# A change to a kernel

A Trainium2 kernel in Tile. Each change is traced through the code before it is run; then its result is given, and at the end why.

## The inputs

From the reference program:

~~~python
D_MODEL = 1024
BATCH = 1
SEQ = 512
DEPTH = 2
EPS_RMS = 1e-6
EPS_LN = 1e-5
W_CONV = D_MODEL
CONV_K = 31
W_POOL = D_MODEL
POOL_WINDOWS = (2, 4, 8, 16)
POOL_GROUPS = len(POOL_WINDOWS)
POOL_GW = W_POOL // POOL_GROUPS
W_EVEN_IN = 3 * W_CONV + 2 * W_POOL
W_EVEN_MIX = W_CONV + W_POOL
LRU_HEADS = 12
LRU_HD = 128
W_LRU = LRU_HEADS * LRU_HD
LRU_CONV_K = 4
LRU_C = 8.0
N_EVEN = (DEPTH + 1) // 2
N_ODD = DEPTH // 2
N_A_LAYERS = DEPTH // 2
N_B_LAYERS = DEPTH - N_A_LAYERS
SSM_GROUP = 16
SSM_GROUPS = D_MODEL // SSM_GROUP
SSM_STATE = 64
SSM_CHUNK = 128
DT_MIN = 1e-3
DT_MAX = 1e-1
HEAD_DIM = 64
N_HEADS = D_MODEL // HEAD_DIM
N_KV_HEADS = N_HEADS // 4
GQA_GROUP = N_HEADS // N_KV_HEADS
WINDOW = 128
ATTN_BLOCK = 128
ROPE_THETA = 500000.0
ROT_DIM = HEAD_DIM // 4
D_FF = 4 * D_MODEL
PLE_DIM = 256
RMS_EPS = 1e-6
NEG_INF = -1e30
_drawn_inputs = setup_inputs
def setup_inputs(seed=0):
    out = dict(first_inputs(seed))
    for name, value in second_inputs(seed + 1).items():
        if name != "x":
            out[name + "_2"] = value
    return out
def setup_inputs(seed=0):
    import zlib
    import numpy as np
    out = dict(_drawn_inputs(seed))
    spreads = {}
    factors = {'norm_even': 4.147,
     'conv_a_b': 8.0,
     'ln_a_g': 8.0,
     'ln_a_b': 8.0,
     'pool_b': 8.0,
     'norm_odd': 6.184,
     'b_rg': 8.0,
     'b_ig': 8.0,
     'norm_mix_2': 6.611,
     'ssm_lambda_re_2': 64.0,
     'ssm_log_dt_2': 2.714,
     'ssm_b_re_2': 3.684,
     'ssm_b_im_2': 3.704,
     'ssm_c_re_2': 3.753,
     'ssm_c_im_2': 3.718,
     'kv_norm_2': 8.0,
     'attn_sinks_2': 24.665,
     'norm_ple_2': 8.0,
     'norm_final_2': 7.99}
    for name, (base, spread) in spreads.items():
        noise = np.random.default_rng([zlib.crc32(name.encode()), seed]).standard_normal(out[name].shape)
        drawn = base * np.exp(spread * noise) if base else spread * noise
        out[name] = __import__('jax').numpy.asarray(drawn.astype(out[name].dtype))
    for name, factor in factors.items():
        out[name] = (out[name] * factor).astype(out[name].dtype)
    return out
~~~

## The kernel

This version passes the check below. Parts that the changes do not touch are left out, as marked.

~~~python
from contextlib import ExitStack, contextmanager, nullcontext
import numpy as np
import concourse.bass as bass
import concourse.tile as tile
from concourse import mybir
F32 = mybir.dt.float32
F32R = mybir.dt.float32r
I32 = mybir.dt.int32
BF16 = mybir.dt.bfloat16
AF = mybir.ActivationFunctionType
ALU = mybir.AluOpType
PSUM = bass.MemoryType.PSUM
T = 512
D = 1024
KC = 31
def pack_w(w):
    k, n = w.shape
    return np.ascontiguousarray(w.reshape(k // 128, 128, n // 128, 128).transpose(2, 1, 0, 3)).reshape(n // 128, 128, k)
def group_w(w):
    n, p, k = w.shape
    c = 1024 // k
    return np.ascontiguousarray(w.reshape(n // c, c, p, k).transpose(0, 2, 1, 3)).reshape(n // c, p, 1024)
def cols(v):
    return np.ascontiguousarray(v.reshape(-1, 128).T)
class Vecs:
    def __init__(self):
        self.parts, self.at, self.n = [], {}, 0
    def add(self, name, a):
        self.at[name] = (self.n, a.shape[1])
        self.parts.append(a)
        self.n += a.shape[1]
    def array(self):
        return np.ascontiguousarray(np.concatenate(self.parts, axis=1))
PF = np.arange(1024).reshape(8, 8, 16).transpose(0, 2, 1).reshape(-1)
PT = np.arange(512).reshape(64, 8).T.reshape(-1)
QH = np.array([[(2 * kp) * 4 + i, (2 * kp + 1) * 4 + i] for kp in range(2) for i in range(4)]).reshape(-1)
QP = (QH[:, None] * 64 + np.arange(64)[None]).reshape(-1)
def gcols(v):
    return cols(v[PF])
def pair_n(a):
    r = a.reshape((32, 2, 64) + a.shape[2:])
    r = np.moveaxis(r, 0, 2)
    return np.ascontiguousarray(r).reshape((128, 32) + a.shape[2:])
def host_layout(i):
    f = {}
    f["xT"] = np.ascontiguousarray(i["x"][0].T[PF]).reshape(8, 128, T)
    f["w_in_even"] = pack_w(i["w_in_even"][0][PF])
    f["pool_w"] = group_w(np.stack([pack_w(i["pool_w"][0, g]) for g in range(4)]).reshape(8, 128, 256))
    f["w_out_even"] = pack_w(i["w_out_even"][0][:, PF])
    f["w_in_odd"] = pack_w(i["w_in_odd"][0][PF])
    f["w_rig"] = np.stack([i["w_rg"][0], i["w_ig"][0]], axis=2).reshape(12, 128, 256)
    f["w_out_odd"] = pack_w(i["w_out_odd"][0][:, PF])
    f["pT"] = np.stack([i["p_2"][0, 0][PT].T.reshape(2, 128, T), i["p_2"][1, 0].T.reshape(2, 128, T)])
    f["w_proj"] = np.stack([group_w(pack_w(i["w_ple_proj_2"][l][:, PF])) for l in range(2)])
    f["w_gate"] = np.stack([pack_w(i["w_ple_gate_2"][l][PF][:, PF]) for l in range(2)])
    f["w_up"] = np.stack([pack_w(i["w_up_2"][l][PF]) for l in range(2)])
    f["w_down"] = np.stack([pack_w(i["w_down_2"][l][:, PF]) for l in range(2)])
    g = i["ssm_w_glu_2"][0][PF]
    f["w_glu"] = pack_w(np.concatenate([g[:, :1024][:, PF], g[:, 1024:][:, PF]], axis=1))
    f["w_k"] = pack_w(i["w_k_2"][PF])
    f["w_v"] = np.ascontiguousarray(i["w_v_2"][PF].reshape(2, 4, 128, 256).transpose(0, 2, 1, 3)).reshape(2, 128, 1024)
    f["w_q"] = pack_w(i["w_q_2"][0][PF][:, QP])
    f["w_o"] = np.stack([group_w(pack_w(i["w_o_2"][0][QP[:512]][:, PF])), group_w(pack_w(i["w_o_2"][0][QP[512:]][:, PF]))])
    b = lambda n: pair_n(i[n][0]).reshape(128, 8, 64).transpose(1, 0, 2)
    c = lambda n: pair_n(i[n][0].transpose(0, 2, 1)).reshape(128, 8, 64).transpose(1, 0, 2)
    g = lambda a: np.repeat(a.reshape(32, 2, 1, 16), 64, axis=2).reshape(8, 4, 128, 16).transpose(0, 2, 1, 3).reshape(8, 128, 64)
    f["bc"] = np.ascontiguousarray(np.concatenate([b("ssm_b_re_2"), b("ssm_b_im_2"), c("ssm_c_re_2"), c("ssm_c_im_2"),
                                                   g(i["final_norm"]), g(i["norm_mix_2"][0])], axis=2))
    v = Vecs()
    v.add("g_even", gcols(i["norm_even"][0]))
    v.add("conv_a_w", np.ascontiguousarray(i["conv_a_w"][0].reshape(KC, 8, 128).transpose(2, 1, 0)).reshape(128, 8 * KC))
    v.add("conv_a_b", cols(i["conv_a_b"][0]))
    v.add("ln_g", cols(i["ln_a_g"][0]))
    v.add("ln_b", cols(i["ln_a_b"][0]))
    v.add("pool_b", cols(i["pool_b"][0]))
    v.add("pool_scale", cols(i["pool_scale"][0]))
    v.add("g_odd", gcols(i["norm_odd"][0]))
    v.add("conv_c_w", np.ascontiguousarray(i["conv_c_w"][0].reshape(4, 12, 128).transpose(2, 1, 0)).reshape(128, 48))
    v.add("conv_c_b", cols(i["conv_c_b"][0]))
    v.add("b_rg", cols(i["b_rg"][0]))
    v.add("b_ig", cols(i["b_ig"][0]))
    v.add("lam", cols(i["lru_lambda"][0]))
    v.add("log_dt", np.repeat(i["ssm_log_dt_2"][0].reshape(32, 2).T, 64, axis=0))
    v.add("lam_re", pair_n(i["ssm_lambda_re_2"][0]))
    v.add("lam_im", pair_n(i["ssm_lambda_im_2"][0]))
    v.add("d", cols(i["ssm_d_2"][0]))
    v.add("g_fin1", gcols(i["final_norm"]))
    v.add("g_fin1_d", cols(i["final_norm"]))
    v.add("g_mix0_d", cols(i["norm_mix_2"][0]))
    for l in range(2):
        v.add(f"g_mix{l}", gcols(i["norm_mix_2"][l]))
# ... lines 92 to 94 left out
    v.add("g_fin2", gcols(i["norm_final_2"]))
    v.add("sinks", np.repeat(i["attn_sinks_2"][0][QH].reshape(1, 16), 128, axis=0))
    f["vecs"] = v.array()
    c = Vecs()
    c.add("ident", np.eye(128, dtype=np.float32))
    fix = np.zeros((128, 30), np.float32)
    o = 0
    for w in (2, 4, 8, 16):
        fix[:, o:o + w] = w / np.minimum(np.arange(1, w + 1), w).astype(np.float32)
        o += w
    c.add("fix", fix)
    c.add("eye16", np.tile(np.eye(16, dtype=np.float32), (8, 1)))
    c.add("chunk", np.repeat(np.arange(64, dtype=np.float32)[None], 128, axis=0))
    c.add("half", np.repeat(np.repeat(np.eye(2, dtype=np.float32)[::-1], 64, axis=0), 16, axis=1))
    c.add("not0", np.repeat((np.arange(64) > 0).astype(np.float32)[None], 128, axis=0))
    f["consts"] = c.array()
    inv = np.float32(500000.0) ** (-np.arange(0, 16, 2, dtype=np.float32) / np.float32(16))
    ang = np.arange(T, dtype=np.float32)[None, :] * inv[:, None].astype(np.float32)
    cs, sn = np.cos(ang, dtype=np.float32), np.sin(ang, dtype=np.float32)
    ct, st = np.ones((2, 64, T), np.float32), np.zeros((2, 64, T), np.float32)
    ct[:, 0:8], ct[:, 8:16], st[:, 0:8], st[:, 8:16] = cs, cs, -sn, sn
    f["rope"] = np.stack([ct.reshape(128, T), st.reshape(128, T)])
    qi = np.arange(128)[:, None] + 128
    kj = np.arange(256)[None, :]
    band = (kj <= qi) & (qi - kj < 128)
    mask = np.where(band, 0.0, -1e30).astype(np.float32)
    first = np.where(kj <= qi - 128, 0.0, -1e30).astype(np.float32)
    f["mask"] = np.concatenate([mask, first], axis=1)
    return f, v.at, c.at
class Kern:
    LOOK = 3
    X0, X1, WARM, EARLY, EAGER = 0, (0, 1), 24, 0, 2
    SMALLP, BN = 3000, 0
    NACT, CACT = range(8), range(0, 8, 2)
    LNC, LNS = (6, 3), (7, 2)
    YA, LNP, SQB, TS = 3, 2, 3, (8, 0, 0)
    SQX, EPOS = (0, 2, 5), (0, 4)
    BOOST = 400
    on_pool = frozenset(range(107))
    def __init__(self, ctx, tc, I, O, vat, cat):
        self.tc, self.nc, self.I, self.O = tc, tc.nc, I, O
        self.vat, self.cat = vat, cat
        P = lambda name, bufs, **k: ctx.enter_context(tc.tile_pool(name=name, bufs=bufs, **k))
        self.p_const = P("const", 1)
        self.p_raw = P("raw", 2)
        self.p_hi = P("whi", 3)
        self.p_lo = P("wlo", 3)
        self.p_h = P("h", 10)
        self.p_xg = P("xg", 16)
        self.p_s = P("small", 4)
        self.ps_st = P("stats", 1, space=PSUM)
        self.dram = P("dram", 1, space=bass.MemoryType.DRAM)
        self.chunks, self.prepped, self.next_prep, self.next_get = [], {}, 0, 0
    _uid = 0
    def uid(self):
        Kern._uid += 1
        return Kern._uid
    @contextmanager
    def phase(self, sq=("sq", 2), accs=1, **banks):
        u = self.uid()
        with self.tc.tile_pool(name=f"ps{u}", bufs=1, space=PSUM, reuse_waits="tile") as self.ps:
            with self.tc.tile_pool(name=f"l{u}", bufs=1, reuse_waits="tile") as self.p_l:
                self.banks, self.sq, self.accs = banks, sq, accs
                yield
    def H(self, name="h"):
        return self.p_h.tile([128, T], F32, tag="h", name=name)
    p_m = None
    def L(self, tag, bufs=1, dt=F32, shape=(128, T)):
        p = self.p_m if self.p_m and tag in ("acc", "sq", "rs") else self.p_l
        return p.tile(list(shape), dt, tag=tag, name=tag, bufs=bufs)
    def X(self):
        return [self.p_xg.tile([128, T], F32R, tag="xg", name="xg") for _ in range(2)]
    def LR(self, tag, bufs):
        return [self.L(tag, bufs, F32R) for _ in range(2)]
    def bank(self, tag="mm"):
        if tag == "st":
            return self.ps_st.tile([128, T], F32, tag="st", name="st")
        return self.ps.tile([128, T], F32, tag=tag, name=tag, bufs=self.banks[tag])
    def V(self, name, j=0, n=1):
        o, w = self.vat[name]
        return self.vecs[:, o + j:o + j + n]
    def act(self, out, in_, func, scale=1.0, bias=0.0):
        self.nc.scalar.activation(out=out, in_=in_, func=func, scale=scale, bias=bias)
    def tt(self, out, a, b, op, eng=None):
        (eng or self.nc.vector).tensor_tensor(out=out, in0=a, in1=b, op=op)
    def mul(self, out, a, b, eng=None):
        self.tt(out, a, b, ALU.mult, eng)
    def add(self, out, a, b, eng=None):
        self.tt(out, a, b, ALU.add, eng)
    def sub(self, out, a, b, eng=None):
        self.tt(out, a, b, ALU.subtract, eng)
    def stt(self, out, a, s, b, op0, op1):
        self.nc.vector.scalar_tensor_tensor(out=out, in0=a, scalar=s, in1=b, op0=op0, op1=op1)
    def ts(self, out, a, s1, op0, s2=None, op1=None, eng=None):
        (eng or self.nc.vector).tensor_scalar(out=out, in0=a, scalar1=s1, scalar2=s2, op0=op0, **({} if op1 is None else {"op1": op1}))
    def after(self, engine=mybir.EngineType.PE):
        return self.tc.issue_after([i for i in self.nc.cur_bb.bb.instructions if i.engine == engine][-1])
    def later(self, n):
        return self.tc.high_priority(offset=-n)
    def queue_w(self, ap, kt, tag=None):
        self.chunks.append((ap, kt, tag))
    def prep(self, n, tags=None):
# ... lines 197 to 201 left out
        with self.tc.high_priority(offset=self.BOOST if n > 3 else 0):
            raw = self.p_raw.tile([128, 1024], F32, tag="raw", name="raw")
            nc.sync.dma_start(out=raw[:, :w], in_=ap)
            hi = self.L(*tags[0], F32R, (128, m)) if tags else self.p_hi.tile([128, 1024], F32R, tag="hi", name="hi")
            self.act(hi[:, :w], raw[:, :w], AF.Copy)
            lo = self.L(*tags[1], F32R, (128, m)) if tags else self.p_lo.tile([128, 1024], F32R, tag="lo", name="lo")
            self.sub(lo[:, :w], raw[:, :w], hi.bitcast(F32)[:, :w], nc.gpsimd if n in self.on_pool else None)
        self.prepped[n] = (hi, lo)
    def get_w(self):
        n = self.next_get
        self.next_get += 1
        while self.next_prep <= min(n + self.LOOK, len(self.chunks) - 1, self.hold - 1):
            self.prep(self.next_prep)
            self.next_prep += 1
        return self.prepped.pop(n)
    def mm3(self, out, w, wk, x, start, stop):
        hi, lo = w
        xh, xl = x
        sl = slice(wk * 128, wk * 128 + 128)
        mm = self.nc.tensor.matmul
        mm(out, hi[:, sl], xh, start=start, stop=False)
        mm(out, hi[:, sl], xl, start=False, stop=False)
        mm(out, lo[:, sl], xh, start=False, stop=stop)
    def split(self, x, tiles, g=None):
        hi, lo = tiles
        if g is None:
            self.act(hi, x, AF.Copy)
            self.sub(lo, x, hi.bitcast(F32))
        else:
            self.act(hi, x, AF.Copy, scale=g)
            self.stt(lo, x, g, hi.bitcast(F32), ALU.mult, ALU.subtract)
        return hi, lo
    def mtile(self, xs, tag="mm", o=None):
        o = self.bank(tag) if o is None else o
        w = self.get_w()
        for k, x in enumerate(xs):
            self.mm3(o, w, k, x, k == 0, k == len(xs) - 1)
        return o
    def square_sum(self, hs, g=None, eng=None):
        acc = self.L("acc", self.accs)
        first = None
        for k, h in enumerate(hs):
            q = self.L(*self.sq)
            if eng:
                self.mul(q, h, h, eng)
            else:
                self.act(q, h, AF.Square, scale=1.0 if g is None else self.V(g, k))
            if k == 0:
                first = q
# ... lines 251 to 253 left out
    def sums(self, hs, w):
        n = w.shape[-1]
        st = self.bank("st")
        for k, h in enumerate(hs):
            q = self.p_xg.tile([128, T], F32, tag="xg", name="sq")
            self.act(q, h, AF.Square)
            for b in range(4):
                self.nc.tensor.matmul(st[:, b * n:b * n + n], q[:, b * 128:b * 128 + 128], w[:, k], start=k + b == 0, stop=k == 7 and b == 3)
        return st[:, 0:4 * n]
    def columns(self, acc, st, o):
        with self.tc.high_priority(offset=1500):
            for b in range(4):
                self.nc.tensor.matmul(st[:, o + b:o + b + 1], acc[:, b * 128:b * 128 + 128], self.ones[:, 0:1], start=True, stop=True)
    def rsqrt_col(self, v):
        w = v.shape[-1]
        s = self.p_s.tile([128, 16], F32, tag="rs", name="rs_s")
        y, e = s[:, 0:w], s[:, w:2 * w]
        with self.tc.high_priority(offset=1500):
            self.ts(y.bitcast(I32), v.bitcast(I32), -0.5, ALU.mult, float(0x5F3759DF), ALU.add)
            for _ in range(3):
                self.stt(e, y, -0.5, y, ALU.mult, ALU.mult)
                self.mul(e, e, v)
                self.stt(y, e, 1.5, y, ALU.add, ALU.mult)
        return y
    def rms_col(self, acc, eps=1e-6, tag="st"):
        st = self.bank(tag)
        self.columns(acc, st, 0)
        v = self.p_s.tile([128, 4], F32, tag="v", name="v_s")
        with self.tc.high_priority(offset=1500):
            self.ts(v, st[:, 0:4], 1.0 / D, ALU.mult, eps, ALU.add)
        return self.rsqrt_col(v)
    def spread_bank(self, d, tag="st"):
        with self.tc.high_priority(offset=1500):
            bc = self.bank(tag)
            for b in range(4):
                self.nc.tensor.matmul(bc[:, 128 * b:128 * b + 128], d[:, b:b + 1].to_broadcast([128, 128]), self.ident, start=True, stop=True)
        return bc
    def spread(self, d, bufs=1, tag="st"):
        out = self.L("rs", bufs)
        self.act(out, self.spread_bank(d, tag), AF.Copy)
        return out
    def rstd(self, hs, tag="st"):
        return self.spread(self.rms_col(self.square_sum(hs), tag=tag), tag=tag)
    def consts(self):
        nc = self.nc
        self.vecs = self.p_const.tile([128, self.I["vecs"].shape[1]], F32, name="vecs")
        nc.sync.dma_start(out=self.vecs, in_=self.I["vecs"])
        ct = self.p_const.tile([128, self.I["consts"].shape[1]], F32, name="ctile")
        nc.scalar.dma_start(out=ct, in_=self.I["consts"])
        C = lambda n: ct[:, self.cat[n][0]:self.cat[n][0] + self.cat[n][1]]
        self.ident, self.fix, self.eye16, self.chunk, self.not0 = (C(n) for n in ("ident", "fix", "eye16", "chunk", "not0"))
        self.half = C("half")
        self.halfpi = self.p_const.tile([128, 1], F32, name="halfpi")
        nc.gpsimd.memset(self.halfpi, 1.5707963267948966)
        self.ones = self.p_const.tile([128, 128], F32, name="ones")
        nc.vector.memset(self.ones, 1.0)
        o = self.bank("st")
        for _ in range(self.WARM):
            nc.tensor.matmul(o[:, 0:128], self.ones, self.ones, start=True, stop=True)
        warm = self.p_const.tile([128, 1], F32, name="warm")
        self.act(warm, self.halfpi, AF.Silu)
        self.tab, self.U, self.acc12 = [], [], []
    def load_x(self, ps=None):
        h = []
        for k in range(8):
            if ps is not None and k == self.X0:
                ps += self.proj_in(1, "big", 16)
            t = self.H("h")
            self.nc.sync.dma_start(out=t, in_=self.I["xT"][k])
            h.append(t)
            for _ in range(self.X1.count(k)):
                self.prep(self.next_prep)
                self.next_prep += 1
        return h
    def even(self, h, behind_norm, extra, tables):
        nc = self.nc
        hw = self.L("hw", 1, F32, (128, 8 * KC))
        self.ts(hw, self.V("conv_a_w", 0, 8 * KC), 0.5, ALU.mult)
        xu, acc = [], None
        for k in range(8):
            q = self.L("b", 9)
            if k in self.SQX:
                self.mul(q, h[k], h[k], nc.gpsimd)
            else:
                self.act(q, h[k], AF.Square)
            xu.append(self.split(h[k], self.LR("big", 16), self.V("g_even", k)))
            if k == 0:
                acc = q
# ... lines 342 to 344 left out
        first = [self.bank() for _ in range(4)]
        ws = [self.get_w() for _ in range(2)]
        for k in range(8):
            for o, w in zip(first, ws):
                self.mm3(o, w, k, xu[k], k == 0, k == 7)
        def more(i, ks):
            for k in ks:
                with self.after():
                    self.mm3(first[i], ws[i], k, xu[k], k == 0, k == 7)
        ws += [self.get_w() for _ in range(2)]
        more(2, range(self.EPOS[0]))
        st = self.bank("st")
        with self.after():
            self.columns(acc, st, 0)
        v = self.p_s.tile([128, 4], F32, tag="v", name="v_s")
        with self.tc.high_priority(offset=1500):
            self.ts(v, st[:, 0:4], 1.0 / D, ALU.mult, 1e-6, ALU.add)
        if self.BN == 0:
            behind_norm()
# ... lines 364 to 366 left out
        more(2, range(self.EPOS[0], self.EPOS[1]))
        with self.after():
            rb = self.spread_bank(rc)
        rs = self.L("rs")
        with self.tc.high_priority(offset=1500):
            self.act(rs, rb, AF.Copy)
        more(2, range(self.EPOS[1], 8))
        more(3, range(8))
        xg = []
        for k in range(8):
            n = self.L("pl", 3)
            self.stt(n, h[k], self.V("g_even", k), rs, ALU.mult, ALU.mult)
            xg.append(self.split(n, self.X()))
        us = []
        for c in range(8):
            th = self.L("th", 2)
            u = self.L("b", 9)
            if c < self.EAGER:
                pv, pg = first[2 * c:2 * c + 2]
                self.mul(th, pg, rs)
                pg = th
                self.mul(u, pv, rs)
                pv = u
            else:
                pv = self.mtile(xg)
                pg = self.mtile(xg)
            self.act(th, pg, AF.Tanh, scale=0.5)
            self.stt(u, th, 1.0, pv, ALU.add, ALU.mult)
            us.append(u)
            if c == self.EAGER - 1:
                if self.BN == 2:
                    behind_norm()
                extra()
        csum = None
        with self.later(4000):
            for c in range(0, 8, 2):
                cs = (c, c + 1)
                ps = [self.bank("cv") for _ in cs]
                for j in range(KC - 2, -1, -1):
                    s = KC - 1 - j
                    for q, y in zip(cs, ps):
                        w = hw[:, q * KC + j:q * KC + j + 1]
                        if s == 1:
                            self.act(y[:, 1:], us[q][:, :T - 1], AF.Identity, scale=w, bias=self.V("conv_a_b", q))
                            self.act(y[:, 0:1], self.ones[:, 0:1], AF.Copy, scale=self.V("conv_a_b", q))
                        else:
                            self.stt(y[:, s:], us[q][:, :T - s], w, y[:, s:], ALU.mult, ALU.add)
                for q, y in zip(cs, ps):
                    self.stt(us[q], us[q], hw[:, q * KC + KC - 1:q * KC + KC], y, ALU.mult, ALU.add)
                    if q == 1:
                        csum = self.L("b", 9)
                        self.add(csum, us[0], us[1])
                    elif q > 1:
                        self.add(csum, csum, us[q])
        conv = us
        yb, ds = [], {}
        def pooled(g):
            w = 2 << g
            ds[g] = []
            for c in range(2):
                pb = self.mtile(xg)
                v = self.L("v", 2)
                self.act(v, pb, AF.Copy)
                cur, sh = v, 1
                while sh < w:
                    n = self.L("pl", 3)
                    nc.scalar.copy(out=n[:, :sh], in_=cur[:, :sh])
                    self.add(n[:, sh:], cur[:, sh:], cur[:, :T - sh])
                    cur, sh = n, sh * 2
                o = w - 2
                self.mul(cur[:, :w], cur[:, :w], self.fix[:, o:o + w])
                self.stt(v, cur, 1.0 / w, v, ALU.mult, ALU.subtract)
                ds[g].append(self.split(v, self.LR("d", 6)))
        pooled(0)
        for g in range(4):
# ... lines 442 to 444 left out
            for c in range(2):
                pg = self.mtile(xg)
                sg = self.L("gt", 3)
                self.act(sg, pg, AF.Silu)
                gates.append(sg)
            if g % 2 == 0:
                pw = self.get_w()
            for c in range(2):
                op = self.bank()
                for k in range(2):
                    self.mm3(op, pw, (g % 2) * 4 + c * 2 + k, ds[g][k], k == 0, k == 1)
                t = gates[c]
                self.stt(t, op, self.V("pool_b", 2 * g + c), t, ALU.add, ALU.mult)
                yb.append(self.split(t, self.LR("big", 16), self.V("pool_scale", 2 * g + c)))
        mu = self.bank("st")
        nc.tensor.matmul(mu, self.ones, csum, start=True, stop=True)
        qs = []
        for c in range(9):
            if c < 8:
                with self.after(mybir.EngineType.DVE) if c else nullcontext():
                    self.stt(conv[c], mu, -1.0 / D, conv[c], ALU.mult, ALU.add)
                q = self.L("sq", self.SQB)
                self.act(q, conv[c], AF.Square)
                qs.append(q)
            if c == 2:
                acc = self.L("acc")
            if c > 1:
                with self.after(mybir.EngineType.DVE):
                    self.add(acc, acc if c > 2 else qs[0], qs[c - 1])
        for m in range(8):
            o = self.mtile(yb)
            self.add(h[m], o, h[m])
        ga, ya = [], []
        for c in range(8):
            pg, w = self.bank(), self.get_w()
            for k in range(8):
                if (c, k) == self.LNC:
                    with self.after():
                        rc = self.rms_col(acc, 1e-5)
                    tables(1)
                if (c, k) == self.LNS:
                    with self.after():
                        lrs = self.spread(rc)
                with self.after() if self.LNC <= (c, k) <= self.LNS else nullcontext():
                    self.mm3(pg, w, k, xg[k], k == 0, k == 7)
            g = self.L("big", 16)
            self.act(g, pg, AF.Silu)
            ga.append(g)
        def normed(c):
            self.mul(conv[c], conv[c], lrs)
            self.act(conv[c], conv[c], AF.Silu, scale=self.V("ln_g", c), bias=self.V("ln_b", c))
        def gated(c):
            self.mul(conv[c], conv[c], ga[c])
        def halved(c):
            ya.append(self.split(conv[c], self.LR("big", 16)))
        for c in range(10 + self.LNP):
            for f, k in ((normed, c), (gated, c - self.LNP), (halved, c - self.LNP - 1)):
                if 0 <= k < 8:
                    with self.after(mybir.EngineType.DVE) if c else nullcontext():
                        f(k)
        tables(2)
        n = self.YA
        ws, os = [self.get_w() for _ in range(n)], [self.bank() for _ in range(n)]
        for k in range(8):
            for o, w in zip(os, ws):
                self.mm3(o, w, k, ya[k], k == 0, k == 7)
        for m in range(8):
            o = os[m] if m < n else self.mtile(ya)
            self.add(h[m], o, h[m])
        return h
    def queue_even(self):
        I = self.I
# ... lines 517 to 531 left out
    G, LAG, XR = 2, 3, 2
    ODD_MS = (range(0, 7), range(7, 8))
    LRU = 300
    def queue_odd(self):
        I = self.I
        for n in range(-self.LAG, 12):
            if n + self.LAG < 12:
                self.queue_w(I["w_in_odd"][n + self.LAG], 8)
            if n >= 0:
                self.queue_w(I["w_rig"][n], 2, "wr")
                self.queue_w(I["w_in_odd"][12 + n], 8)
        for ms in self.ODD_MS:
            for q in range(2):
                for m in ms:
                    self.queue_w(I["w_out_odd"][m][:, 768 * q:768 * q + 768], 6)
    def odd(self, h):
        nc = self.nc
        xg = [self.split(h[k], self.X(), self.V("g_odd", k)) for k in range(8)]
        acc = self.square_sum(h)
        rs = None
        ysp = []
        heads = {}
        G = self.G
        for n in range(-self.LAG, 12):
            if n + self.LAG < 12:
                n += self.LAG
                px = self.mtile(xg)
                if rs is None:
                    rs = self.spread(self.rms_col(acc))
                xr = self.L("xr", self.XR)
                self.mul(xr, px, rs)
                xc = self.L("xc", 2 + self.LAG)
                self.act(xc, xr, AF.Identity, scale=self.V("conv_c_w", 4 * n + 3), bias=self.V("conv_c_b", n))
                for j in range(3):
                    s = 3 - j
                    self.stt(xc[:, s:], xr[:, :T - s], self.V("conv_c_w", 4 * n + j), xc[:, s:], ALU.mult, ALU.add)
                heads[n] = xc, self.split(xc, self.LR("xs", 2 + 2 * self.LAG))
                n -= self.LAG
            if n < 0:
# ... lines 571 to 576 left out
            if n % G == 0:
                grp = [self.L(t, 2, F32, (128, G, T)) for t in ("x", "i", "gt")]
            x, i, gt = (t[:, n % G] for t in grp)
            self.act(x, pr, AF.Sigmoid, bias=self.V("b_rg", n))
            self.act(i, pi, AF.Sigmoid, bias=self.V("b_ig", n))
            self.ts(x, x, self.sp4[:, n:n + 1], ALU.mult, 0.0, ALU.add, eng=nc.gpsimd)
            self.mul(i, i, xc, nc.gpsimd)
            pg = self.mtile(xg, "yp")
            self.mul(gt, pg, rs)
            if n % G == G - 1:
                with self.later(self.LRU):
                    ysp += self.lru(*grp)
        out = [None] * 8
# ... lines 590 to 598 left out
        return out
    def lru(self, x, i, gt):
        nc = self.nc
        e, u = (self.L(t, 1, F32, (128, self.G, T)) for t in "eu")
        self.act(u, gt, AF.Tanh, scale=0.5)
        self.stt(gt, u, 1.0, gt, ALU.add, ALU.mult)
        self.act(u, x, AF.Tanh)
        self.act(e, x, AF.Exp, scale=-2.0)
        self.act(x, u, AF.Sqrt)
        self.ts(e, e, 0.5, ALU.mult, 0.5, ALU.add, eng=nc.gpsimd)
        self.stt(u, u, 1.0, e, ALU.add, ALU.mult)
        self.stt(u, u, 2.0, e, ALU.subtract, ALU.mult)
        self.stt(x, u, -2.0, x, ALU.mult, ALU.mult)
        self.mul(x, x, i)
        self.ts(u, u, -2.0, ALU.mult, -1.0, ALU.add, eng=nc.gpsimd)
        ys = []
        for k in range(self.G):
            y = e[:, k]
            nc.vector.tensor_tensor_scan(out=y, data0=u[:, k], data1=x[:, k], initial=0.0, op0=ALU.mult, op1=ALU.add)
            self.stt(y, y, 0.5, gt[:, k], ALU.mult, ALU.mult)
            ys.append(self.split(y, self.LR("y", 24)))
        return ys
    def odd_out(self, m, o, h):
        n = self.H("h3")
        v = lambda a: a.rearrange("p (c s) -> p s c", s=8)
        self.add(n.rearrange("p (s c) -> p s c", s=8), v(o), v(h))
        if len(self.tab):
            r = self.L("xc", 2 + self.LAG)
            self.act(r.rearrange("p (s c) -> p s c", s=8), n.rearrange("p (s c) -> p s c", s=8)[:, ::-1], AF.Copy)
            du = self.dram.tile([128, T], F32, name=f"du{m}")
            self.nc.gpsimd.dma_start(out=du.rearrange("(s h) (g c) -> h g s c", s=8, g=8).rearrange("h g s c -> (h g) s c"),
                                     in_=r.rearrange("p (s c) -> p s c", s=8))
            U = self.p_xg.tile([128, 8, 64], F32, tag="xg", name="U")
            self.nc.gpsimd.dma_start(out=U.rearrange("p g c -> p (g c)"), in_=du)
            self.U.append(U)
            for k, g in enumerate((1.0, self.V("g_fin1", m))):
                q = self.L(*(self.sq if m else ("acc", 2)))
                self.act(q, n, AF.Square, scale=g)
                if m == 0:
                    self.acc12.append(q)
# ... lines 639 to 641 left out
    def exp_small(self, x, w, P, out=None):
        nc = self.nc
        k, r, p = P("xs_k"), P("xs_r"), P("xs_p")
        self.ts(k, x, 1.4426950408889634, ALU.mult, 126.0, ALU.min)
        self.ts(k, k, -126.0, ALU.max, 12582912.0, ALU.add)
        self.ts(k, k, -12582912.0, ALU.add)
        self.stt(r, k, -0.693359375, x, ALU.mult, ALU.add)
        self.stt(r, k, 2.12194440054690583e-4, r, ALU.mult, ALU.add)
        self.ts(p, r, 1.0 / 5040, ALU.mult)
        for c in (1 / 720, 1 / 120, 1 / 24, 1 / 6, 0.5, 1.0):
            self.stt(p, p, c, r, ALU.add, ALU.mult)
        self.ts(k, k, 127.0, ALU.add, 8388608.0, ALU.mult)
        ki = P("xs_i", I32)
        nc.vector.tensor_copy(out=ki, in_=k)
# ... lines 656 to 658 left out
    def odd_vectors(self):
        P = lambda nm, dt=F32: self.L("sv_" + nm, 1, dt, (128, 12))
        lam = self.V("lam", 0, 12)
        na, u, s, z, p, q = P("na"), P("su"), P("ss"), P("sz"), P("sp"), P("sq")
        self.act(na, lam, AF.Abs)
        self.ts(na, na, -1.0, ALU.mult)
# ... lines 665 to 675 left out
        C = lambda nm, w: self.p_const.tile([128, w], F32, name=nm)
# ... lines 677 to 688 left out
        src = x
# ... lines 690 to 695 left out
    def table_small(self):
        nc = self.nc
        P = lambda n, dt=F32: self.L("ts_" + n, 1, dt, (128, 32))
# ... lines 699 to 704 left out
        th = P("th")
        self.mul(th, lim, dt)
        r = self.reduce_angle(th, 32, None, "sa")
        sn, cs, sh, ab = P("sn"), P("cs"), P("sh"), P("ab")
        with self.tc.high_priority(offset=1500):
# ... lines 710 to 747 left out
        m8, th8 = self.p_const.tile([128, 32], F32, name="m8"), P("th8")
# ... lines 749 to 755 left out
    SHARED, OWN, HOT, TLATE = 4, 8, 9000, 8000
    def tables(self, small):
        nc = self.nc
        Q = lambda n, w, bufs=1: self.L("tq_" + n, bufs, F32, (128, w))
# ... lines 760 to 769 left out
        for ft in range(8):
            eng = nc.gpsimd if ft < self.OWN else nc.vector
            eng2 = nc.gpsimd if ft < self.SHARED else nc.vector
            tS, tO, tM, tR = (self.dram.tile([p, w], F32, name=f"{n}{ft}")
# ... lines 774 to 785 left out
            for q in range(2):
# ... lines 787 to 813 left out
                F = lambda n, b=1: Q(n, 256, b).rearrange("p (a j h) -> p a j h", a=2, j=8)
                def cmul(out, a, b, c, d, op, eng):
                    u = F("u" if eng is nc.gpsimd else "u2")
                    self.tt(out, a, b, ALU.mult, eng)
                    self.tt(u, c, d, ALU.mult, eng)
                    self.tt(out, out, u, op, eng)
# ... lines 820 to 872 left out
    def proj_in(self, l, tag, bufs):
        ps = []
        for k in range(2):
            t = self.L(tag, bufs)
            self.nc.sync.dma_start(out=t, in_=self.I["pT"][l, k])
            ps.append(t)
        return ps
    def proj(self, l, ps, tag, bufs, out_tag, out_bufs):
        xs = [self.split(t, self.LR(tag, bufs)) for t in ps]
        out = self.dram.tile([8, 128, T], F32, name=f"proj{l}")
        w = []
        def block(m):
            if m % 4 == 0:
                w.append(self.get_w())
            o = self.bank()
            for k in range(2):
                self.mm3(o, w[-1], (m % 4) * 2 + k, xs[k], k == 0, k == 1)
            t = self.L(out_tag, out_bufs)
            self.act(t, o, AF.Copy)
            self.nc.scalar.dma_start(out=out[m], in_=t)
        return out, block
    def queue_proj(self, l):
        for c in range(2):
            self.queue_w(self.I["w_proj"][l, c], 8)
    hold = 10000
    def queue_glu(self):
        self.hold = len(self.chunks) + 2
        for m in range(8):
            self.queue_w(self.I["w_glu"][m], 8)
            self.queue_w(self.I["w_glu"][8 + m], 8)
    GLAG, FILL, AHEAD = 5, (4, 2, 1, 3, 1, 1, 1, 1, 1, 1), 1
    B0P = B1P = ()
    SEQ = 1
    def s5(self, h, fill, glu):
        nc = self.nc
        U = self.U
        ys = []
        live = {}
        Rs = []
        def enter(ft):
            tS, tO, tM, tR = self.tab[ft]
            S = self.L("x", 2, F32, (128, 2, 512))
            if ft % 2:
                O = [self.p_xg.tile([128, 4, 128], F32, tag="xg", name="O") for _ in range(2)]
            else:
                o = self.L("i", 2, F32, (128, 8, 128))
                O = o[:, 0:4], o[:, 4:8]
# ... lines 920 to 930 left out
        def rotations(*fts):
            for ft in fts:
                R = self.L("y", 24, F32, (128, 2, 256))
                nc.sync.dma_start(out=R.rearrange("p r n -> p (r n)"), in_=self.tab[ft][3])
                Rs.append(R)
# ... lines 936 to 940 left out
        def behind(f, *a, **k):
            with self.after():
                f(*a, **k)
        def fillers(n):
            for _ in range(n):
                behind(*next(blocks))
# ... lines 947 to 951 left out
        s = self.p_s.tile([128, 24], F32, tag="st", name="st_s")
        v, t = s[:, 0:8], s[:, 8:12]
        with self.tc.high_priority(offset=1500):
# ... lines 955 to 960 left out
        with self.tc.high_priority(offset=1500):
# ... lines 962 to 981 left out
        def states(ft):
            S, O, M = live[ft]
# ... lines 984 to 991 left out
            C, N = (R[:, k].rearrange("p (a c) -> p a c", a=4) for k in range(2))
# ... lines 993 to 1016 left out
        def leave(ft):
# ... lines 1018 to 1030 left out
            dy = self.dram.tile([128, T], F32, name=f"dy{ft}")
# ... lines 1032 to 1045 left out
        def part(i, k):
            self.mm3(gb[i], gw[i], k, ys[k], k == 0, k == 7)
        enter(2)
        def advance(ft):
            states(ft)
            live["dve"] = [i for i in nc.cur_bb.bb.instructions if i.engine == mybir.EngineType.DVE][-1]
# ... lines 1052 to 1084 left out
    def glu(self, h, ys, gb):
        for m in range(8):
            pa, pb = (gb[2 * m + k] if m < 2 else self.mtile(ys) for k in range(2))
            s = self.L("xs", 2 + 2 * self.LAG)
            self.act(s, pb, AF.Tanh, scale=0.5)
            self.stt(s, s, 1.0, pa, ALU.add, ALU.mult)
            self.stt(h[m], s, 0.5, h[m], ALU.mult, ALU.add)
        return h
    def queue_mlp(self, l):
        I = self.I
        for half in range(2):
            for m in range(16):
                self.queue_w(I["w_up"][l, 16 * half + m], 8)
            for m in range(8):
                for q in range(2):
                    k = 2048 * half + 1024 * q
                    self.queue_w(I["w_down"][l, m][:, k:k + 1024], 8)
# ... lines 1102 to 1105 left out
        for half in range(2):
# ... lines 1107 to 1134 left out
    def rstd_of(self, acc):
        return self.spread(self.rms_col(acc))
    def queue_gate(self, l):
        for m in range(8):
            self.queue_w(self.I["w_gate"][l, m], 8)
# ... lines 1140 to 1165 left out
    def queue_attn(self):
        I = self.I
        for m in range(2):
            self.queue_w(I["w_k"][m], 8)
        for n, c in (("v", (0, 1)), ("q", (0, 1))) if self.VF else (("q", (0, 1)), ("v", (0, 1))):
            for m in c:
                self.queue_w(I["w_" + n][m], 8)
        for m in range(2, 8):
            self.queue_w(I["w_q"][m], 8)
        for kp in range(2):
            for m in range(4):
                self.queue_w(I["w_o"][kp, m], 8)
    def roped(self, o, n, tiles, scale):
        nc = self.nc
        q = self.L("rq", self.RQ)
# ... lines 1181 to 1189 left out
        hi, lo = tiles
        self.act(hi, q, AF.Copy, scale=scale)
        self.stt(lo, q, scale, hi.bitcast(F32), ALU.mult, ALU.subtract)
        return hi, lo
    def attention(self, h):
        nc = self.nc
        mm = nc.tensor.matmul
        big = lambda: self.L("o", 4, F32R, (128, 4, T))
# ... lines 1198 to 1215 left out
        rs = self.spread(rc)
# ... lines 1217 to 1221 left out
        qs, live, outs = {}, {}, {}
        def query(n, part, tag="mm"):
            if part == 0:
                live["q"] = self.bank(tag), self.get_w()
            o, w = live["q"]
            for k in range(4 * part, 4 * part + 4):
                self.mm3(o, w, k, xq[k], k == 0, k == 7)
            if part:
                qs[n] = self.roped(o, n, self.LR("q", 8), 0.125)
# ... lines 1231 to 1249 left out
        def scores(u):
# ... lines 1251 to 1254 left out
            P = self.L("P", 2, F32, (128, 2, 2, 256))
            sm = self.p_s.tile([128, 24], F32, tag="sm", name="sm")
# ... lines 1257 to 1287 left out
        def turned(u):
            s, b = divmod(u, 4)
            P = live[u]
# ... lines 1291 to 1332 left out
        def output(kp, m, tag):
            if m % 2 == 0:
                live["w"] = self.get_w()
            o = self.bank(tag)
            for k in range(4):
                self.mm3(o, live["w"], (m % 2) * 4 + k, [x[:, k] for x in outs[kp]] if kp else outs[kp][k], k == 0, k == 3)
            self.add(h[m], o, h[m])
        def behind(f, *a):
            if self.FORCE:
                with self.after():
                    f(*a)
            else:
                f(*a)
# ... lines 1346 to 1353 left out
        for _ in range(self.APRE[0]):
# ... lines 1355 to 1374 left out
    SQP, RQ, VF, ROPEQ = 1, 2, 0, 1
    APRE = 2, 0
    AFILL = 2, 1, 1, 1, 1, 1, 1, 1, 1, 1, 1, 1, 1, 1, 1, 1
    ORDER = "sfvft"
    ORDER0 = "fsft"
    FORCE = True
    HALVES = slice(0, 256), slice(256, 512)
    def final(self, h):
# ... lines 1383 to 1395 left out
        with self.after(mybir.EngineType.DVE):
            for c in self.HALVES:
                bs = range(c.start // 128, c.stop // 128)
                st, bc = self.bank("st"), self.bank()
                v = self.p_s.tile([128, 4], F32, tag="v", name="v_s")
# ... lines 1401 to 1416 left out
    FPOOL = 0, 4
    def store(self, h):
        q = self.nc.sync, self.nc.scalar, self.nc.gpsimd
        for k in range(8):
            q[k % 2].dma_start(out=self.O["yT"][k], in_=h[k])
    def run(self, upto="final"):
        stages = ["even", "odd", "s5", "glu", "mlp0", "ple0", "attn", "mlp1", "ple1", "final"]
        last = stages.index(upto)
        on = lambda n: stages.index(n) <= last
# ... lines 1426 to 1460 left out
            def extra():
                if on("odd"):
                    with self.after(mybir.EngineType.DVE), self.later(3000):
                        self.odd_vectors()
                if on("s5"):
                    self.ft = self.tables(self.small)
                    tables(0)
            def behind_norm():
                if on("s5"):
                    if self.BN:
                        with self.after(mybir.EngineType.DVE):
                            self.small = next(small)
                    else:
                        self.small = next(small)
            def tables(i):
                if on("s5"):
                    with self.later(self.TLATE if i == 0 else 0), self.after(mybir.EngineType.DVE) if i else nullcontext():
                        for _ in range(self.TS[i]):
                            next(self.ft)
# ... lines 1480 to 1484 left out
                    def fill():
                        blocks = []
                        for l in range(1 if early else 2):
                            pj[l], block = self.proj(l, self.proj_in(l, "xs", 2 + 2 * self.LAG), "y", 24, "y", 24)
                            blocks += [(block, m) for m in range(8)]
                        return blocks
# ... lines 1491 to 1496 left out
        with self.tc.tile_pool(name="m", bufs=1, reuse_waits="tile") as self.p_m:
# ... lines 1498 to 1514 left out
def kernel(**inputs):
# ... lines 1516 to 1519 left out
    ins = {k: nc.dram_tensor(f"in_{k}", a.shape, mybir.dt.from_np(a.dtype), kind="ExternalInput").ap() for k, a in feeds.items()}
    outs = {"yT": nc.dram_tensor("out_yT", (8, 128, T), F32, kind="ExternalOutput").ap()}
# ... lines 1522 to 1530 left out
~~~

## The check

Each version is built for the chip and then run in the instruction-level simulator with its race detector on. The run must end, and the outputs must be finite and agree with the reference within bounds. A version can fail by a data race, a semaphore race, a deadlock, NaN or inf, wrong values, a read of memory that it has not written, or a refusal by the build. The simulator fills memory that was never written with NaN and refuses most reads of bytes that still belong to an earlier tile. Tile gives a tile its slot at its first write; tiles of one tag take their slots in the order in which the code first writes them, while other ready work may be reordered; a deadlock over slots is found when the kernel is built.

## Change 1, to the kernel above

~~~diff
--- before.py
+++ after.py
@@ -41,6 +41,12 @@
     r = a.reshape((32, 2, 64) + a.shape[2:])
     r = np.moveaxis(r, 0, 2)
     return np.ascontiguousarray(r).reshape((128, 32) + a.shape[2:])
+def conv_rows(w):
+    k, a, o, p = np.arange(3)[:, None, None, None], np.arange(4)[:, None, None], np.arange(4)[:, None], np.arange(4)
+    j = KC - 1 - (4 * (4 * k - a + 3) + p - o)
+    taps = np.where(((j >= 0) & (j < KC))[..., None], w[np.clip(j, 0, KC - 1)], np.float32(0))
+    r = taps.reshape(3, 4, 4, 4, 8, 16, 8).transpose(4, 1, 6, 2, 0, 5, 3)
+    return np.ascontiguousarray(r).reshape(8, 128, 192)
 def host_layout(i):
     f = {}
     f["xT"] = np.ascontiguousarray(i["x"][0].T[PF]).reshape(8, 128, T)
@@ -68,8 +74,8 @@
                                                    g(i["final_norm"]), g(i["norm_mix_2"][0])], axis=2))
     v = Vecs()
     v.add("g_even", gcols(i["norm_even"][0]))
-    v.add("conv_a_w", np.ascontiguousarray(i["conv_a_w"][0].reshape(KC, 8, 128).transpose(2, 1, 0)).reshape(128, 8 * KC))
-    v.add("conv_a_b", cols(i["conv_a_b"][0]))
+    f["conv_a_w"] = conv_rows(i["conv_a_w"][0])
+    v.add("conv_a_b", np.repeat(i["conv_a_b"][0].reshape(32, 32).T, 4, axis=0))
     v.add("ln_g", cols(i["ln_a_g"][0]))
     v.add("ln_b", cols(i["ln_a_b"][0]))
     v.add("pool_b", cols(i["pool_b"][0]))
@@ -106,6 +112,7 @@
     c.add("eye16", np.tile(np.eye(16, dtype=np.float32), (8, 1)))
     c.add("chunk", np.repeat(np.arange(64, dtype=np.float32)[None], 128, axis=0))
     c.add("half", np.repeat(np.repeat(np.eye(2, dtype=np.float32)[::-1], 64, axis=0), 16, axis=1))
+    c.add("own", np.tile(np.repeat(np.eye(8, dtype=np.float32), 4, axis=0), (4, 1)))
     c.add("not0", np.repeat((np.arange(64) > 0).astype(np.float32)[None], 128, axis=0))
     f["consts"] = c.array()
     inv = np.float32(500000.0) ** (-np.arange(0, 16, 2, dtype=np.float32) / np.float32(16))
@@ -129,6 +136,7 @@
     LNC, LNS = (6, 3), (7, 2)
     YA, LNP, SQB, TS = 3, 2, 3, (8, 0, 0)
     SQX, EPOS = (0, 2, 5), (0, 4)
+    TAPP = ()
     BOOST = 400
     on_pool = frozenset(range(107))
     def __init__(self, ctx, tc, I, O, vat, cat):
@@ -302,7 +310,7 @@
         nc.scalar.dma_start(out=ct, in_=self.I["consts"])
         C = lambda n: ct[:, self.cat[n][0]:self.cat[n][0] + self.cat[n][1]]
         self.ident, self.fix, self.eye16, self.chunk, self.not0 = (C(n) for n in ("ident", "fix", "eye16", "chunk", "not0"))
-        self.half = C("half")
+        self.half, self.own = C("half"), C("own")
         self.halfpi = self.p_const.tile([128, 1], F32, name="halfpi")
         nc.gpsimd.memset(self.halfpi, 1.5707963267948966)
         self.ones = self.p_const.tile([128, 128], F32, name="ones")
@@ -327,8 +335,6 @@
         return h
     def even(self, h, behind_norm, extra, tables):
         nc = self.nc
-        hw = self.L("hw", 1, F32, (128, 8 * KC))
-        self.ts(hw, self.V("conv_a_w", 0, 8 * KC), 0.5, ALU.mult)
         xu, acc = [], None
         for k in range(8):
             q = self.L("b", 9)
@@ -377,54 +383,83 @@
             n = self.L("pl", 3)
             self.stt(n, h[k], self.V("g_even", k), rs, ALU.mult, ALU.mult)
             xg.append(self.split(n, self.X()))
-        us = []
+        conv, csum, ready = [None] * 8, None, {}
+        def phases(c, u):
+            cu = self.dram.tile([128, T], F32, name=f"cu{c}")
+            nc.sync.dma_start(out=cu, in_=u)
+            zs = []
+            for q in range(4):
+                z = self.L("big", 16).rearrange("p (g t) -> p g t", g=4)
+                nc.gpsimd.memset(z[0:96, :, 0:3], 0.0)
+                for a in range(4):
+                    src = bass.AP(cu.tensor, cu.offset + 16384 * q, [[128, 32], [4096, 4], [1, 125 + a]])
+                    nc.sync.dma_start(out=z[32 * a:32 * a + 32, :, 3 - a:128], in_=src)
+                zs.append(z)
+            ready[c] = zs
+        def taps(c):
+            wd = self.L("wd", 2, F32, (128, 192))
+            nc.sync.dma_start(out=wd, in_=self.I["conv_a_w"][c])
+            self.act(wd, wd, AF.Copy, scale=0.5)
+            ws = []
+            for k in range(3):
+                w = self.L(*(("sq", self.SQB), ("gt", 3))[c % 2])
+                self.tt(w.rearrange("p (g d o) -> p g d o", g=16, d=8),
+                        wd[:, 64 * k:64 * k + 64].rearrange("p (g o) -> p g o", g=16).unsqueeze(2).to_broadcast([128, 16, 8, 4]),
+                        self.own.unsqueeze(1).unsqueeze(3).to_broadcast([128, 16, 8, 4]), ALU.mult, nc.gpsimd if c in self.TAPP else None)
+                ws.append(w)
+            ready[c] = ready[c], ws
+        def convolve(c):
+            zs, ws = ready.pop(c)
+            y = self.bank("cv")
+            for q in range(4):
+                for k in range(3):
+                    for g in range(4):
+                        w = ws[k][:, 32 * (4 * q + g):32 * (4 * q + g) + 32]
+                        with self.after():
+                            nc.tensor.matmul(y[32 * g:32 * g + 32, 128 * q + 4 * k:128 * q + 128], w, zs[q][:, g, 0:128 - 4 * k],
+                                             start=k == 0, stop=k == 2, tile_position=(0, 32 * g))
+            o = self.L("v", 2)
+            for q in range(4):
+                self.act(o[:, 128 * q:128 * q + 128], y[:, 128 * q:128 * q + 128], AF.Identity, bias=self.V("conv_a_b", 4 * c + q))
+            cy = self.dram.tile([T, 128], F32, name=f"cy{c}")
+            nc.scalar.dma_start(out=cy.rearrange("(q p) t -> p q t", p=128), in_=o.rearrange("p (q t) -> p q t", q=4))
+            conv[c] = self.L("b", 9)
+            nc.sync.dma_start(out=conv[c], in_=cy.rearrange("(h p) t -> h (p t)", p=4))
         for c in range(8):
             th = self.L("th", 2)
-            u = self.L("b", 9)
+            u = self.L("pl", 3)
             if c < self.EAGER:
                 pv, pg = first[2 * c:2 * c + 2]
                 self.mul(th, pg, rs)
                 pg = th
-                self.mul(u, pv, rs)
-                pv = u
+                m = self.L("v", 2)
+                self.mul(m, pv, rs)
+                pv = m
             else:
                 pv = self.mtile(xg)
                 pg = self.mtile(xg)
             self.act(th, pg, AF.Tanh, scale=0.5)
-            self.stt(u, th, 1.0, pv, ALU.add, ALU.mult)
-            us.append(u)
+            p4 = lambda x: x.rearrange("p (t o) -> p t o", o=4)
+            self.stt(u.rearrange("p (o t) -> p t o", o=4), p4(th), 1.0, p4(pv), ALU.add, ALU.mult)
+            phases(c, u)
             if c == self.EAGER - 1:
                 if self.BN == 2:
                     behind_norm()
                 extra()
-        csum = None
-        with self.later(4000):
-            for c in range(0, 8, 2):
-                cs = (c, c + 1)
-                ps = [self.bank("cv") for _ in cs]
-                for j in range(KC - 2, -1, -1):
-                    s = KC - 1 - j
-                    for q, y in zip(cs, ps):
-                        w = hw[:, q * KC + j:q * KC + j + 1]
-                        if s == 1:
-                            self.act(y[:, 1:], us[q][:, :T - 1], AF.Identity, scale=w, bias=self.V("conv_a_b", q))
-                            self.act(y[:, 0:1], self.ones[:, 0:1], AF.Copy, scale=self.V("conv_a_b", q))
-                        else:
-                            self.stt(y[:, s:], us[q][:, :T - s], w, y[:, s:], ALU.mult, ALU.add)
-                for q, y in zip(cs, ps):
-                    self.stt(us[q], us[q], hw[:, q * KC + KC - 1:q * KC + KC], y, ALU.mult, ALU.add)
-                    if q == 1:
-                        csum = self.L("b", 9)
-                        self.add(csum, us[0], us[1])
-                    elif q > 1:
-                        self.add(csum, csum, us[q])
-        conv = us
+            if c:
+                taps(c - 1)
+            if c > 1:
+                convolve(c - 2)
         yb, ds = [], {}
         def pooled(g):
             w = 2 << g
             ds[g] = []
             for c in range(2):
                 pb = self.mtile(xg)
+                if g == 0:
+                    if c == 0:
+                        taps(7)
+                    convolve(6 + c)
                 v = self.L("v", 2)
                 self.act(v, pb, AF.Copy)
                 cur, sh = v, 1
@@ -456,6 +491,9 @@
                 t = gates[c]
                 self.stt(t, op, self.V("pool_b", 2 * g + c), t, ALU.add, ALU.mult)
                 yb.append(self.split(t, self.LR("big", 16), self.V("pool_scale", 2 * g + c)))
+        csum = self.L("b", 9)
+        for c in range(1, 8):
+            self.add(csum, csum if c > 1 else conv[0], conv[c])
         mu = self.bank("st")
         nc.tensor.matmul(mu, self.ones, csum, start=True, stop=True)
         qs = []
@@ -494,9 +532,10 @@
             self.mul(conv[c], conv[c], lrs)
             self.act(conv[c], conv[c], AF.Silu, scale=self.V("ln_g", c), bias=self.V("ln_b", c))
         def gated(c):
-            self.mul(conv[c], conv[c], ga[c])
+            v = ga[c].rearrange("p (t o) -> p o t", o=4)
+            self.mul(v, conv[c].rearrange("p (o t) -> p o t", o=4), v)
         def halved(c):
-            ya.append(self.split(conv[c], self.LR("big", 16)))
+            ya.append(self.split(ga[c], self.LR("big", 16)))
         for c in range(10 + self.LNP):
             for f, k in ((normed, c), (gated, c - self.LNP), (halved, c - self.LNP - 1)):
                 if 0 <= k < 8:
~~~

### Trace

1. The hunks, in order.
   - `conv_rows` builds taps as [8,128,192].
   - `host_layout` feeds `conv_a_w` as its own array, with `conv_a_b` as [128,32].
   - `consts` gains `own`, [128,8].
   - `TAPP = ()` is new.
   - `self.own` is bound.
   - `hw` is removed.
   - `phases` adds DRAM `cu{c}` and four "big" tiles `z` per c.
   - `taps` adds "wd" (2 slots) and three tiles in "sq" or "gt".
   - `convolve` adds a "cv" bank, a "v" tile, DRAM `cy{c}` and a "b" tile.
   - `u` moves from "b" to "pl" and is stored phase-major; `m` takes "v".
   - The VectorE tap loop is removed.
   - `pooled(0)` runs `taps(7)` and `convolve(6 + c)`.
   - `csum` is built after the pool stage.
   - `gated` now writes `ga[c]`, and `halved` splits `ga[c]`.

2. Does `z` hold the right samples? `u` holds time 4t+o at column 128o+t. The source AP starts at 16384q, which is row 32q. Step 128 over 32 gives row i//4 and phase i%4, and step 4096 is 8 rows. So partition 32a+4d+p, group g, column s holds channel 32q+8g+d at block s-3+a. Trip a=0 writes columns 3..127 (125 elements), a=1 writes 2..127, and a=3 writes 0..127 (128). The memset of `z[0:96, :, 0:3]` zeroes the heads for a=0..2, and partitions 96..127 are written whole. Nothing is left unwritten. The highest element for q=3, g=3 is in row 127, inside `cu`.

3. Is the sign in `conv_rows` reversed? Output block B reads s=B-4k, hence input block B-4k-3+a. The lag is 4(4k-a+3)+out-in. The transpose (4,1,6,2,0,5,3) puts the axis named o into the rows (input phase) and the one named p into the columns (output phase). So `p - o` is out minus in. Lag 0 comes from k=0, a=3; lag 30 comes among others from k=2, a=3 with p-o=-2. Values outside 0..30 are masked to zero. The taps agree.

4. Do the weights pick the right channel? Column 32(4q+g)+4d'+o of `w` is `wd[row, 64k+4(4q+g)+o] * own[row, d']`. Row 32a+4d+p of `own` is one only at d'=d. All three k slices are filled, 16·8·4=512 columns each. `own` is in the constant tile before it is read.

5. Can `start` destroy a partial sum in the shared "cv" bank? The Trainium skill's PSUM page says a `first_mm` matmul clears bits over the bank times the written quadrants, leaving the data. Quadrant g gets q=0: k=0,1,2 and only then q=1: k=0. `with self.after()` keeps that TensorE order, so each group is finished before the next clear. For k=1 the output is 128q+4..128q+127, whose bits k=0 has just set. All matmuls use K=128, so there are no different row tiles, and the four column tiles lie on separate quadrants.

6. Bias and return path. Row 32g+4d+o is 4(8g+d)+o. `conv_a_b` at column 4c+q holds b[128c+32q+8g+d] there. `cy` row 128q+4i+o is 4(32q+i)+o, so reading with `p=4` yields `conv[c]` as channel by (o,t). The factor 0.5 lies on the taps and not on the bias, matching the old `hw`. The DRAM round trips are tracked tiles; `src` is made from `cu.tensor` and `cu.offset`, so its producer remains visible by its tensor.

7. Does the layer norm mix orders? `csum`, `mu`, `acc` and `lrs` are all phase-major like `conv`. `gated` views `ga[c]` as "p (t o) -> p o t" and writes natural time. The product is in the right order.

8. Small tags. Even c takes three "sq", odd c three "gt". `taps(2)` at c=3 follows `convolve(0)` at c=2, which freed its three. `taps(7)` in "gt" is consumed by `convolve(7)` before any `sg`. "b" carries 8 `conv` plus `csum`, which is 9 of 9. Space: `hw` drops 992 bytes and `vecs` loses 992-96, while "wd" adds 1536 and `own` 32, so the total shrinks.

9. "big" during the convolution, 16 slots. `xu` takes 16, all read by the `first` matmuls. `phases(0..3)` then take 16; `phases(4)` needs the four of c=0, and `convolve(0)` was written at c=2. For c=7, `convolve(3)` at c=5 has freed c=3. The 16 `yb` tiles come after `convolve(7)`. No cycle here.

10. "big" at the end of `even`. After the `mtile(yb)` pass, `yb` is free, and the eight `ga` tiles hold 8 slots. The old `gated(c)` was the last reader of `ga[c]`, one position before `halved(c)`, so it freed the slot before the two `ya` tiles. The new last reader is the split in `halved`: `self.act(hi, x, AF.Copy)` and then `self.sub(lo, x, hi.bitcast(F32))` with x=`ga[c]`. So `ga[c]` is alive until its own `lo` is written.

11. Counting the trips. c=0: 8 ga + 2 = 10, then 9 after `ga[0]` goes. c=3: 5 ga + 6 ya + 2 = 13, then 12. c=6: 2 ga + 12 ya + 2 = 16, then 15 after `ga[6]` goes. c=7: 1 ga + 14 ya = 15; `hi` takes the 16th; `lo` needs a 17th.

12. Can any slot come free for that last `lo`? `ga[7]` waits for the very `sub` that writes `lo`. `ya[0..6]` are read by every `self.mtile(ya)` for m=3..7, each of which also reads `ya[7]`, and these are written later in code. `hi` of c=7 is read by the same `sub` and by those matmuls. `yb`, `z` and `xu` are already gone. "big" is given 16 in each of these calls, and `p_m` serves only "acc", "sq" and "rs". Reordering cannot help, since every remaining holder depends on the blocked write.

13. Weighing. The convolution arithmetic, the written bits and the DRAM layouts close. Acceptance of `tile_position` by the builder is not shown in print, but nothing printed speaks against it. The slot cycle in "big" at `halved(7)` holds on every schedule and should be found when the kernel is built, before anything is run. The forecast is a deadlock.

Verdict before the run: it deadlocks (chance of passing: 4 in 100).

### Result

The version deadlocked.

~~~text
DeadlockException: Deadlock detected!
Tile hi_4510 (needed by I-4511, InstActivation from kernel.py::185) is waiting for a slot of tag 'hi' (without tag= or offset=, a tile's tag is its name) of pool 'whi' (bufs=3); all of that tag's slots are held by hi_4331, hi_4364, hi_4415.
Tile raw_4520 (needed by I-4521, InstDMACopy from kernel.py::212) is waiting for a slot of tag 'raw' (without tag= or offset=, a tile's tag is its name) of pool 'raw' (bufs=2); all of that tag's slots are held by raw_4508, raw_4514.
Tile big_4505 (needed by I-4507, InstTensorTensor from kernel.py::187) is waiting for a slot of tag 'big' (without tag= or offset=, a tile's tag is its name) of pool 'l1' (bufs=16); all of that tag's slots are held by big_4450, big_4462, big_4463, big_4469, big_4470, big_4476, big_4477, big_4483, big_4484, big_4490, big_4491, big_4495, big_4496, big_4500, big_4501, big_4504.
If the tiles on a line above must be live at the same time, raise bufs= for their tag or give some of them another tag.
  line 1561, in kernel: with tile.TileContext(nc, schedule_with_timeline_sim=True) as tc:
~~~

## Trying a fix

Steps 10 to 12 found this fault. `big_4505` is the last `lo` from `halved(7)`; its 16 holders are `ga[7]`, 14 earlier `ya` tiles and the new `hi`. The `hi` and `raw` lines follow behind it. A repair must release `ga[c]` in `gated`.

~~~diff
--- before.py
+++ after.py
@@ -534,5 +534,7 @@
         def gated(c):
             v = ga[c].rearrange("p (t o) -> p o t", o=4)
-            self.mul(v, conv[c].rearrange("p (o t) -> p o t", o=4), v)
+            y = self.L("pl", 3)
+            self.mul(y.rearrange("p (t o) -> p o t", o=4), conv[c].rearrange("p (o t) -> p o t", o=4), v)
+            ga[c] = y
         def halved(c):
             ya.append(self.split(ga[c], self.LR("big", 16)))
~~~

The product now lies in "pl", so `gated(7)` is the last reader of the gate's "big" slot. `halved(7)` then needs 14 + 2 = 16 of 16. `gated(k+1)` precedes `halved(k)`, so two products live at once, within three slots that the pool stage has left free. No space is added and time order stays natural. The remaining risk is a fault that the deadlock hid, mainly the hand-built `src` access pattern or the convolution's values; a pass is likely. Chance of passing: 82 in 100.

The patched version passed the check.

The run confirms that the slot cycle is gone and that the outputs agree with the reference; the patched version was not run on a chip. The patch cures the fault for the check and keeps the whole convolution change. It gives up the in-place product: `gated(3)` now waits for `halved(0)` to free one of three "pl" slots. The "gt" tag, whose three slots are also idle since the pool stage, is another candidate by the same count, but no run tried it. The statement above that a repair must release `ga[c]` in `gated` is too strong: a seventeenth "big" slot, if the memory has room, or another tag for one of the last tiles would break this cycle too.

## Why change 1 failed

The rule, which the slot message applies, is that a tile holds its slot until its last access, here a read, is done. In the kernel before the change, the product went back into `conv[c]`, a "b" tile. `gated(7)` was then the last reader of `ga[7]`, and its "big" slot was free before `halved(7)` took two more.

On a chip. The build stops while the instructions are being ordered, so no program exists and nothing reaches a chip.

The trace in hindsight. The forecast of a deadlock was right. Steps 10 to 12 decided it, and their count holds. The results bear out step 10's claim that moving the last read from `gated` to `halved` keeps the slot: with that read back in `gated`, the build goes through. The doubt over `tile_position` in step 13 is answered by the patched version, which keeps those matmuls and passed; the same pass supports the conclusions of steps 2 to 9 together, though no run tested them singly. Step 9 counts `xu` as all 16 "big" tiles, while `proj_in(1, "big", 16)` in `load_x` depends on a left-out caller; the finding does not use that count.

To carry over. When an edit moves the last use of a tile to a later point, as a result that overwrites its input does, find that tile's new last reader and recount its tag at the trip that needs the most slots. Here that is the last trip, where the next tiles of the same tag are allocated while it is still held.
